# A change to a kernel

A Trainium2 kernel in raw Bass. Each change is traced through the code before it is run; then its result is given, and at the end why.

## The inputs

From the reference program:

~~~python
D_MODEL = 1024
BATCH = 1
SEQ = 256
DEPTH = 2
GRID_W = 64
N_MIXERS = 2
NORM_EPS = 1e-6
ROPE_THETA = 10000.0
RET_HEADS = 4
RET_DK = 256
RET_DV = 512
RET_QK = RET_HEADS * RET_DK
RET_V = RET_HEADS * RET_DV
RET_CHUNK = 128
ATT_HEADS = 8
ATT_KV_HEADS = 2
ATT_HD = 128
ATT_GROUP = ATT_HEADS // ATT_KV_HEADS
ATT_Q = ATT_HEADS * ATT_HD
ATT_KV = ATT_KV_HEADS * ATT_HD
Q_BLOCK = 128
D_FF = 2816
N_EXPERTS = 8
TOP_K = 2
D_FF_EXPERT = 3584
kernel_name = 'hybrid_retention_gqa_moe_adaln_encoder'
_drawn_inputs = setup_inputs
def setup_inputs(seed: int = 0) -> dict:
    key = jax.random.key(seed)
    ks = iter(jax.random.split(key, 40))
    D = D_MODEL
    def nrm(shape, scale):
        return jax.random.normal(next(ks), shape, jnp.float32) * scale
    def gain(n):
        return 1.0 + nrm((n,), 0.02)
    a = 5.0 + jnp.arange(RET_HEADS, dtype=jnp.float32)
    base_logit = jnp.log(2.0 ** a - 1.0)
    inp = {}
    inp['x'] = nrm((BATCH, SEQ, D), 1.0)
    inp['c'] = nrm((BATCH, D), 1.0)
    inp['l0_ada_w'] = nrm((D, 6 * D), 0.5 * D ** -0.5)
    inp['l0_ada_b'] = nrm((6 * D,), 0.01)
    inp['l0_norm1_g'] = gain(D)
    inp['l0_norm2_g'] = gain(D)
    inp['l0_ret_w_in'] = nrm((D, 2 * RET_QK + 2 * RET_V), D ** -0.5)
    inp['l0_ret_decay_logit'] = base_logit[None, :] + nrm((2, RET_HEADS), 0.01)
    inp['l0_ret_gn_g'] = gain(RET_V)
    inp['l0_ret_w_out'] = nrm((RET_V, D), RET_V ** -0.5)
    inp['l0_ffn_w_gate'] = nrm((D, D_FF), D ** -0.5)
    inp['l0_ffn_w_up'] = nrm((D, D_FF), D ** -0.5)
    inp['l0_ffn_w_down'] = nrm((D_FF, D), D_FF ** -0.5)
    inp['l1_ada_w'] = nrm((D, 6 * D), 0.5 * D ** -0.5)
    inp['l1_ada_b'] = nrm((6 * D,), 0.01)
    inp['l1_norm1_g'] = gain(D)
    inp['l1_norm2_g'] = gain(D)
    inp['l1_attn_w_qkv'] = nrm((D, ATT_Q + 2 * ATT_KV), D ** -0.5)
    inp['l1_attn_q_norm_g'] = gain(ATT_HD)
    inp['l1_attn_k_norm_g'] = gain(ATT_HD)
    inp['l1_attn_w_out'] = nrm((ATT_Q, D), ATT_Q ** -0.5)
    inp['l1_moe_w_router'] = nrm((D, N_EXPERTS), D ** -0.5)
    inp['l1_moe_b_router'] = nrm((N_EXPERTS,), 0.01)
    inp['l1_moe_w_gate'] = nrm((N_EXPERTS, D, D_FF_EXPERT), D ** -0.5)
    inp['l1_moe_w_up'] = nrm((N_EXPERTS, D, D_FF_EXPERT), D ** -0.5)
    inp['l1_moe_w_down'] = nrm((N_EXPERTS, D_FF_EXPERT, D), D_FF_EXPERT ** -0.5)
    inp['final_ada_w'] = nrm((D, 2 * D), 0.5 * D ** -0.5)
    inp['final_ada_b'] = nrm((2 * D,), 0.01)
    inp['final_norm_g'] = gain(D)
    return inp
def setup_inputs(seed=0):
    import zlib
    import numpy as np
    out = dict(_drawn_inputs(seed))
    spreads = {}
    factors = {'l0_ada_b': 3.97,
     'l0_norm1_g': 5.802,
     'l0_norm2_g': 5.995,
     'l0_ret_gn_g': 6.686,
     'l1_ada_b': 4.733,
     'l1_norm1_g': 8.0,
     'l1_norm2_g': 18.632,
     'l1_attn_q_norm_g': 8.0,
     'l1_attn_k_norm_g': 8.0,
     'l1_moe_b_router': 29.209,
     'final_ada_b': 4.39,
     'final_norm_g': 7.756}
    for name, (base, spread) in spreads.items():
        noise = np.random.default_rng([zlib.crc32(name.encode()), seed]).standard_normal(out[name].shape)
        drawn = base * np.exp(spread * noise) if base else spread * noise
        out[name] = jnp.asarray(drawn.astype(out[name].dtype))
    for name, factor in factors.items():
        out[name] = (out[name] * factor).astype(out[name].dtype)
    return out
~~~

## The kernel

This version passes the check below. Parts that the changes do not touch are left out, as marked.

~~~python
from contextlib import ExitStack
import numpy as np
import concourse.bass as bass
from concourse import mybir
P = 128
D = 1024
SEQ = 256
TT = SEQ // P
KT = D // P
GRID_W = 64
RH, RDK, RDV = 4, 256, 512
RQK, RV = RH * RDK, RH * RDV
# ... lines 13 to 35 left out
N_FF = FF // FCH
# ... lines 37 to 52 left out
AC = 512
AK = KT // 2
A_IN = 8
A_FIN = A_IN
A_L1 = A_FIN + 4
A_FF = A_L1
A_AT = A_FF + N_FF - 1
A_END = A_AT + 2
# ... lines 61 to 71 left out
def shape_constants():
# ... lines 73 to 75 left out
    c[:, C_TRI:C_TRI + P] = np.triu(np.ones((P, P)), 1)
# ... lines 77 to 81 left out
        for half in range(2):
# ... lines 83 to 98 left out
def encoder(nc, x, l0_ada_w, l0_ada_b, l0_norm2_g, l0_ret_w_in, l0_ret_decay_logit,
            l0_ret_gn_g, l0_ret_w_out, l0_ffn_w_gate, l0_ffn_w_up, l0_ffn_w_down, l1_ada_w, l1_ada_b,
            l1_norm1_g, l1_norm2_g, l1_attn_w_qkv, l1_attn_q_norm_g, l1_attn_k_norm_g, l1_attn_w_out,
            l1_moe_w_router, l1_moe_b_router, l1_moe_w_gate, l1_moe_w_up, l1_moe_w_down,
# ... lines 103 to 109 stand in the diff
        def sb(name, shape, dt=F32):
            o = top[0]
            n = int(np.prod(shape))
            top[0] = o + (n + 7) // 8 * 8
            return at(name, shape, o, dt)
        def sem(name):
            return ctx.enter_context(nc.semaphore(name))
        stage = sb("stage", [RING, UW])
        lo = at("lo", [RING, UW], 0, F32R)
        hi = sb("hi", [HRING, UW], F32R)
        ada_at = top[0]
# ... lines 121 to 127 stand in the diff
        vecs = at("vecs", [4, KT], mods_at)
        pm = at("pm", [4, KT], mods_at + 4 * KT)
        xr = at("xr", [TT, D], mods_at + 3 * D)
        xs = sb("xs", [TT, D])
        h_at = top[0]
        hs = sb("hs", [TT, D])
        gn = at("gn", [RV], h_at)
        g_at = top[0]
        normg = sb("normg", [D])
        ropet = at("ropet", [3, 256], g_at)
        xT1 = at("xT1", [AK, SEQ], g_at)
# ... lines 139 to 147 stand in the diff
        decln = sb("decln", [2 * RH])
        gstat = sb("gstat", [8, 6])
        gmv = sb("gmv", [8, 2])
        groot = sb("groot", [8])
        grstd = sb("grstd", [8])
        comb = sb("comb", [TT, E])
# ... lines 154 to 159 stand in the diff
        squares = at("squares", [TT, D], R + 28 * KW)
        pre_w = [at(f"pre_w{i}", [KT, 2, HALF], R + 32 * i * KW) for i in range(2)]
# ... lines 162 to 168 left out
        yT_hi = at("yT_hi", [2 * KT, SEQ], R + 16 * KW, F32R)
        yT_lo = at("yT_lo", [2 * KT, SEQ], R + 32 * KW, F32R)
# ... lines 171 to 176 stand in the diff
        faT_hi = at("faT_hi", [2, SEQ], R + 20 * KW, F32R)
        faT_lo = at("faT_lo", [2, SEQ], R + 22 * KW, F32R)
# ... lines 179 to 233 left out
        assert base + 4 * (R + 64 * KW) <= nc.sbuf_usable_end, (base + 4 * (R + 64 * KW), nc.sbuf_usable_end)
        bank = ctx.enter_context(nc.psum_tensor("bank", [P, 8, 512], F32))
# ... lines 236 to 241 stand in the diff
        iota = cst[:, C_IOTA:C_IOTA + P]
        eps = cst[:, C_EPS:C_EPS + 1]
# ... lines 244 to 259 left out
        xT_out = sem("xT_out")
        h0_hi = sem("h0_hi")
# ... lines 262 to 267 stand in the diff
        const_in = sem("const_in")
        x_in = [sem(f"x_in{t}") for t in range(TT)]
# ... lines 270 to 351 left out
        e_hi = sem("e_hi")
        e_lo = sem("e_lo")
# ... lines 354 to 366 stand in the diff
        y_sent = sem("y_sent")
        y_go = sem("y_go")
# ... lines 369 to 404 left out
        def _(sp):
            sp.sem_inc(w_used, RING)
            for i in range(2):
                sp.sem_inc(a_free[i], 1)
            sp.sem_inc(a_sum, 2)
            sp.sem_inc(a_out, 1)
            sp.sem_inc(proj_out, 3)
            sp.sem_inc(y_sent, 1)
            sp.sem_inc(scale_done, 1)
            sp.sem_inc(h_ready, TT)
            sp.sem_inc(tr_done, 4)
            sp.sem_inc(hT_hi_done, 4)
            sp.sem_inc(hT_done, 4)
            sp.sem_inc(g_tr, 1)
# ... lines 419 to 429 left out
            def load_ada(c, half, w, bias, col, more=0):
                sp.wait_ge(a_free[half], c + 1 + more)
                sp.dma_start(ada_w[:, half], rows(w)[:, AK * half:AK * half + AK, bass.ds(col, AC)]).then_inc(a_load[half], 16)
                if half == 0:
                    sp.dma_start(ada_b[0:1, :], bias.unsqueeze(0)[:, bass.ds(col, AC)]).then_inc(a_load[half], 16)
# ... lines 435 to 450 left out
            sp.sem_inc(w_load[0], 16)
# ... lines 452 to 459 left out
            for u in range(4, 2 * N_IN):
                load_in(u)
                for a in ((u - 6,) if 6 <= u < 8 else (u - 8,) if 10 <= u else ()):
                    load_ada(a // 2, a % 2, l0_ada_w, l0_ada_b, 2 * D + (a // 2) * AC)
# ... lines 464 to 466 left out
            def load_fin(i):
                load_ada(A_FIN + i // 2, i % 2, final_ada_w, final_ada_b, (i // 2) * AC)
# ... lines 469 to 484 left out
            def load_dense(it, q):
                b = U_FF + 2 + 3 * q
                cols = bass.ds(it * (2 * FCH) + (q + 1) * FCH, FCH)
                load_pair(b, 0, cols, it * 6)
                load_pair(b + 1, 4, cols, it * 6)
                load(b + 2, fd_v[:, bass.ds(it * 4 + 2 * q, 2), :], it * 6)
            load_dense(0, 0)
            load_ada(A_FF, 0, l1_ada_w, l1_ada_b, 0)
            load_dense(0, 1)
            load_ada(A_FF, 1, l1_ada_w, l1_ada_b, 0)
            load_ada(A_FF + 1, 0, l1_ada_w, l1_ada_b, AC)
            with sp.Fori(0, (N_FF - 1) // 2 - 1) as it:
                for q in range(2, 4):
                    load_dense(it, q)
                    load_ada(A_FF + q - 1, 1, l1_ada_w, l1_ada_b, it * (2 * AC) + (q - 1) * AC, it * 2)
                    load_ada(A_FF + q, 0, l1_ada_w, l1_ada_b, it * (2 * AC) + q * AC, it * 2)
            load(U_QKV - 1, fd_v[:, 2 * (N_FF - 1):2 * N_FF, :])
            for k in range(6):
                if k == 3:
                    load_ada(A_AT - 1, 1, l1_ada_w, l1_ada_b, (A_AT - 1 - A_L1) * AC)
# ... lines 505 to 509 left out
            def load_gate_up(e, b, col, more):
                for m, wv in ((0, mg_v), (2, mu_v)):
                    for g in range(2):
                        load(b + m + g, wv[e, :, 4 * g:4 * g + 4, col] if isinstance(e, int) else
                             wv[bass.ds(e, 1), :, 4 * g:4 * g + 4, col].rearrange("a p k n -> p (a k) n"), more)
            def load_down(e, b, kt, more):
                for g in range(2):
                    ks = bass.ds(kt + 2 * g, 2)
                    load(b + g, md_v[e, :, ks, :] if isinstance(e, int) else
# ... lines 519 to 525 left out
            for half in range(2):
                load_ada(A_AT, half, l1_ada_w, l1_ada_b, (A_AT - A_L1) * AC)
            chunks(0, 0, 1, 4)
            load_ada(A_AT + 1, 0, l1_ada_w, l1_ada_b, (A_AT + 1 - A_L1) * AC)
            chunks(0, 0, 4, 5)
            load_ada(A_AT + 1, 1, l1_ada_w, l1_ada_b, (A_AT + 1 - A_L1) * AC)
# ... lines 532 to 544 left out
        def _(pool):
# ... lines 546 to 555 left out
            def rotate(x1, x2, co, si, shape, tmp, last):
# ... lines 557 to 561 left out
                nc.gpsimd.tensor_tensor(x1, ta, tb, ALU.subtract)
# ... lines 563 to 619 left out
            pool.wait_ge(y_zero, 32)
            with pool.Fori(1, passes) as w:
# ... lines 622 to 628 stand in the diff
                pool.wait_ge(g_tr, w)
                pool.wait_ge(snext_done, w * 2 - 1)
                pool.sem_inc(grow_free, 1)
# ... lines 632 to 636 left out
                pool.sem_inc(y_go, 1)
# ... lines 638 to 643 left out
                pool.sem_inc(y_sent, 1)
                nc.gpsimd.tensor_copy(sidx[:, 0:1], snext[:, 0:1]).then_inc(sidx_done, 1)
            pool.wait_ge(g_tr, passes)
            pool.sem_inc(grow_free, 1)
            pool.wait_ge(scale_done, 5)
            m = pool.value_load(meta[0:1, 2 * N_TAB + 1:2 * N_TAB + 2], min_val=0, max_val=3) * UNITS_ITEM
            for t in range(TT):
                for r, dst_ap in enumerate((moe[:, t, :], ysec[t][:, :])):
                    pool.wait_ge(w_used, m + (RING + U_END - 36 + 6 * (2 * t + r)))
                    pool.sem_inc(y_go, 1)
# ... lines 654 to 659 left out
        def _(act):
# ... lines 661 to 665 left out
            def high(b, more=0, occ=0):
                act.wait_ge(w_load[b % RING], 32 * (b // RING + 1) + occ * 32)
                if b not in (U_FF + 1, U_QKV + 1):
                    act.wait_ge(w_used, RING + b - HRING + 1 + more)
                nc.scalar.copy(hi_of(b), stage[:, b % RING, :]).then_inc(hi_done, 1)
# ... lines 671 to 676 stand in the diff
                if s != 3 and tiles[0] == 0:
                    nc.scalar.activation(warm[:, s:s + 1], eps, ACT.Sqrt)
                for t in tiles:
                    if after[t]:
                        act.wait_ge(resid, after[t])
                    nc.scalar.activation((squares1 if s == 1 else squares)[:, t, :], xs[:, t, :], ACT.Square,
                                         accum_out=ssq[:, t:t + 1]).then_inc(s_link, 1)
                n_link[0] += len(tiles)
                for i, t in enumerate(tiles):
                    act.wait_ge(s_link, n_link[0] - len(tiles) + 1 + i)
                    nc.scalar.activation(root[:, t:t + 1], ssq[:, t:t + 1], ACT.Sqrt, scale=1.0 / D, bias=eps).then_inc(root_done, 1)
            def high_T(s, tiles=(0, 1)):
                for i in range(2 * tiles[0], 2 * tiles[-1] + 2):
                    act.wait_ge(tr_done, 4 * s + i + 1)
                    t, g = i // 2, i % 2
                    nc.scalar.copy(hT_hi[:, 4 * g:4 * g + 4, t * P:(t + 1) * P],
# ... lines 693 to 697 left out
            for t in range(TT):
                act.wait_ge(x_in[t], 16)
                nc.scalar.activation(bank[:, 5:7, :].rearrange("p b n -> p (b n)"), xs[:, t, :], ACT.Square,
                                     accum_out=ssq[:, t:t + 1]).then_inc(s_link, 1)
                n_link[0] += 1
                act.wait_ge(s_link, n_link[0])
                nc.scalar.activation(root[:, t:t + 1], ssq[:, t:t + 1], ACT.Sqrt, scale=1.0 / D, bias=eps).then_inc(root_done, 1)
            for t in range(TT):
                act.wait_ge(p_rstd, t + 1)
                nc.scalar.activation(xr[:, t, :], xs[:, t, :], ACT.Copy, scale=rstd[:, t:t + 1]).then_inc(xr_done, 1)
            act.wait_ge(xr_tr, 1)
            for n, b in enumerate((5, 6, 3, 7)):
                nc.scalar.copy((xT0, xT1)[n // 2][:, 2 * (n % 2):2 * (n % 2) + 2, :],
# ... lines 711 to 719 left out
            def take_chunk(cc):
                act.wait_ge(w_used, RING + U_RET + in_ends(cc) + 1)
                for t in range(TT):
                    src = bank[:, PAIRS[cc % 3][t], :]
                    if cc < 8:
                        ins = nc.scalar.copy(proj[:, cc, t, :], src)
# ... lines 726 to 728 left out
            def q_take(h):
# ... lines 730 to 732 left out
                nc.scalar.copy(rqk[h][:, 0], bank[:, 4 if h else 7, :].rearrange("p (k n) -> p k n", k=2)).then_inc(qT_done, 1)
            def k_take(h):
                act.wait_ge(qk_tr, 2 * h + 2)
                nc.scalar.copy(rqk[h][:, 1], bank[:, 5 if h else 0, :].rearrange("p (k n) -> p k n", k=2)).then_inc(kT_done, 1)
# ... lines 737 to 740 left out
            nc.scalar.copy(hi[:, 0, 0:UW // 2], stage[:, 0, 0:UW // 2]).then_inc(hi_half, 1)
            act.wait_ge(w_load[0], 32)
            nc.scalar.copy(hi[:, 0, UW // 2:UW], stage[:, 0, UW // 2:UW]).then_inc(hi_done, 1)
# ... lines 744 to 747 left out
            for u in range(4, 2 * N_IN + 1):
# ... lines 749 to 754 left out
                if u >= 14 and u % 2 == 0:
                    c = (u - 12) // 2
                    ada_take(c, mod_at(2 * D + c * AC))
# ... lines 758 to 775 left out
            def y_take(h):
                act.wait_ge(y_done, 2 * h + 2)
                act.wait_ge(st_done, 2 * h + 2)
                for t in range(TT):
                    nc.scalar.copy(proj[:, 4 + h, t, :], bank[:, (7, 2)[t], :]).then_inc(yraw_done, 1)
            def y_high(h):
                for t in range(TT):
                    act.wait_ge(y_tr, 2 * h + t + 1)
                    nc.scalar.copy(yT_hi[:, 4 * h:4 * h + 4, t * P:(t + 1) * P],
                                   bank[:, 4 + t, :].rearrange("p (k n) -> p k n", k=4)).then_inc(yT_hi_done, 1)
            ada_take(A_IN - 1, mod_at(2 * D + (A_IN - 1) * AC))
# ... lines 787 to 806 left out
            def fin_take(a):
                if a:
                    act.wait_ge(row_out, 16 * a)
# ... lines 810 to 818 stand in the diff
            fin_take(2)
            def half_square(t, n):
# ... lines 821 to 824 left out
            for t in range(TT):
# ... lines 826 to 828 left out
                nc.scalar.activation(root[:, t:t + 1], gstat[:, t, 1:2], ACT.Sqrt, scale=1.0 / D,
                                     bias=gstat[:, 4 + t, 0:1]).then_inc(root_done, 1)
                high_T(1, (t,))
            def f_silu_step(cc):
                act.wait_ge(w_used, RING + U_FF + 2 if isinstance(cc, int) and cc == 0 else cc * 3 + (RING + U_FF + 1))
                act.wait_ge(f_act, cc)
                nc.scalar.activation(fsil[:, :, :], bank[:, 0:2, 0:FCH], ACT.Silu).then_inc(f_silu, 1)
            def f_high_act(cc, dst=faT_hi):
                act.wait_ge(f_tr, cc + 1)
                nc.scalar.copy(dst[:, :, :], bank[:, 2, :].rearrange("p (k n) -> p k n", k=2)).then_inc(f_hi, 1)
            def f_chunk(it, q, pair):
# ... lines 840 to 845 stand in the diff
                    ada_take(A_FF + q - 2, mod_at(it * (2 * AC) + (q - 2) * AC), it * 2)
                f_high_act(cc - 1)
                high(b + 2, it * 6, it)
            f_chunk(0, 0, False)
            fin_take(3)
            f_chunk(0, 1, False)
            with act.Fori(1, (N_FF - 1) // 2) as it:
# ... lines 853 to 858 stand in the diff
            high(U_QKV + 1)
            ada_take(A_AT - 2, mod_at((A_AT - 2 - A_L1) * AC))
# ... lines 861 to 869 left out
            def aq_take(i):
                act.wait_ge(aq_tr, i + 1)
                dst_ap = akT[:, :, :] if i == 0 else aqT[:, 2 * i - 2:2 * i, :]
                nc.scalar.copy(dst_ap, bank[:, AQ_BANK[i], :].rearrange("p (k n) -> p k n", k=2)).then_inc(aq_out, 1)
# ... lines 874 to 882 left out
            def pT_take(h):
# ... lines 884 to 886 left out
                nc.scalar.copy(probT[:, h % 2], bank[:, 6, :].rearrange("p (k n) -> p k n", k=2)).then_inc(at_pT, 1)
            def o_take(h):
                act.wait_ge(at_o, h + 1)
                nc.scalar.copy(oT_hi[:, h, :], bank[:, O_BANK[h], 0:SEQ]).then_inc(o_hi, 1)
            def high_o(k):
                b = U_AOUT + k
                act.wait_ge(w_load[b % RING], 32 * (b // RING + 1))
                nc.scalar.copy(hi_o(k), stage[:, b % RING, :]).then_inc(hi_done, 1)
            def qkv_copy(i):
                n = QKV_ORDER[i]
                act.wait_ge(w_used, RING + U_QKV + 2 * i + 2)
                for t in range(TT):
                    nc.scalar.copy(qkv[:, t, n * CB:(n + 1) * CB], bank[:, QKV_BANK[i][t], :]).then_inc(qkv_out, 1)
# ... lines 900 to 922 left out
            ada_take(A_AT - 1, mod_at((A_AT - 1 - A_L1) * AC))
# ... lines 924 to 929 left out
            for h in range(AH):
# ... lines 931 to 939 left out
                if h == 4:
                    act.wait_ge(r_in, 32)
                    nc.scalar.copy(wr_hl[:, :, 0:E], wr[:, :, :]).then_inc(r_w, 1)
# ... lines 943 to 946 left out
            def copy_rows(t):
                act.wait_ge(h_ready, 2 * 3 + t + 1)
                act.dma_start(h_dram[t * P:(t + 1) * P, :], hs[:, t, :]).then_inc(hrow_out, 16)
                nc.scalar.copy(hh[:, t, :], hs[:, t, :]).then_inc(hh_done, 1)
            def high_e(b, more=0, occ=0):
                act.wait_ge(w_load[b % RING], 32 * (b // RING + 1) + occ * 32)
                nc.scalar.copy(hi_e(b), stage[:, b % RING, :]).then_inc(hi_done, 1)
# ... lines 954 to 969 left out
            def take_gathered(w):
                act.wait_ge(gath, w * 2 + 1)
                nc.scalar.copy(hg_hi[:, :, :], bank[:, 6:8, :].rearrange("p b (k n) -> p (b k) n", k=4)).then_inc(hg_hi_done, 1)
            def take_rows(w):
                act.wait_ge(g_tr, w + 1)
                act.wait_ge(w_used, w * UNITS_ITEM + (RING + U_MOE - 4))
                nc.scalar.copy(hg_hi[:, :, :], bank[:, 6:8, :].rearrange("p b (k n) -> p (b k) n", k=4)).then_inc(hg_hi_done, 1)
            def take_index(w, first=False):
                act.wait_ge(put_tr, w + 1)
                if first:
                    nc.scalar.copy(ix[:, 0:24], bank[:, 3, 0:24]).then_inc(put_done, 1)
                else:
                    act.wait_ge(gidx_done, w)
                    act.wait_ge(snext_done, w * 2)
                    nc.scalar.copy(ix[:, 0:9], bank[:, 3, 0:9]).then_inc(put_done, 1)
# ... lines 985 to 988 left out
            def e_high_act(n, dst=eaT_hi):
                act.wait_ge(e_tr, n + 1)
                nc.scalar.copy(dst[:, :, :], bank[:, 2, :].rearrange("p (k n) -> p k n", k=4)).then_inc(e_hi, 1)
            def take_down(n):
                act.wait_ge(dn_w, n + 1)
                cols = slice(n * CB, (n + 1) * CB)
                nc.scalar.copy(dn_hi[:, cols], dnw[n][:, :]).then_inc(dn_hi_done, 1)
            def take_out(w, used):
                act.wait_ge(w_used, used)
                act.wait_ge(y_sent, w)
                nc.scalar.copy(yout[:, :], bank[:, 4:6, :].rearrange("p b n -> p (b n)")).then_inc(dn_out, 1)
# ... lines 1000 to 1021 left out
            for j in range(2, N_EC - 1):
                chunk(U_MOE - 2 + 6 * j, j, 0, 0)
                if j > 3:
                    ada_take(A_AT + j - 4, mod_at((A_AT + j - 4 - A_L1) * AC))
# ... lines 1026 to 1055 left out
            nc.scalar.copy(ix[:, 30:31], bank[:, 3, SEQ:SEQ + 1])
            nc.scalar.copy(put[:, 0:SEQ], bank[:, 3, 0:SEQ]).then_inc(put_done, 1)
# ... lines 1058 to 1068 left out
        def _(dve):
# ... lines 1070 to 1073 left out
                dve.wait_ge(v_link, n_link[0])
            def low(b, more=0):
# ... lines 1076 to 1082 stand in the diff
                acc = ada_acc[:, c % 2, :]
                for j in range(AK):
                    k = AK * half + j
                    ins = nc.vector.scalar_tensor_tensor(out=acc, in0=ada_w[:, half, j, :], scalar=cact[:, k:k + 1],
                                                         in1=acc if k else ada_b[:, :], op0=ALU.mult, op1=ALU.add)
                    if k < KT - 1:
                        ins.then_inc(a_step, 1)
                        dve.wait_ge(a_step, (KT - 1) * c + k + 1 + more * (KT - 1))
# ... lines 1091 to 1096 stand in the diff
                dve.wait_ge(g_in, 16 * s)
                if took:
                    dve.wait_ge(a_out, 1 + took)
                nc.vector.scalar_tensor_tensor(out=m[:, 1, :], in0=m[:, 1, :], scalar=1.0, in1=normg[:, :],
                                               op0=ALU.add, op1=ALU.mult).then_inc(scale_done, 1)
            def norm(s, after=(0, 0)):
# ... lines 1103 to 1111 left out
                for t in range(TT):
# ... lines 1113 to 1115 left out
                    link(nc.vector.reciprocal(rstd[:, t:t + 1], root[:, t:t + 1]))
                    nc.vector.scalar_tensor_tensor(out=hs[:, t, :], in0=hs[:, t, :], scalar=rstd[:, t:t + 1],
                                                   in1=m[:, 0, :], op0=ALU.mult, op1=ALU.add).then_inc(h_ready, 1)
            def low_T(s, tiles=(0, 1)):
                for i in range(2 * tiles[0], 2 * tiles[-1] + 2):
                    dve.wait_ge(hT_hi_done, 4 * s + i + 1)
                    t, g = i // 2, i % 2
                    nc.vector.tensor_tensor(hT_lo[:, 4 * g:4 * g + 4, t * P:(t + 1) * P],
                                            bank[:, 4 + i, :].rearrange("p (k n) -> p k n", k=4),
                                            hT_hi[:, 4 * g:4 * g + 4, t * P:(t + 1) * P].bitcast(F32),
                                            ALU.subtract).then_inc(hT_done, 1)
            def residual(s, order, used):
                m = mods[:, s % 2, 2]
                for (n, t, src), u in zip(order, used):
                    cols = slice(n * CB, (n + 1) * CB)
                    if u is None:
# ... lines 1132 to 1162 left out
            def low_pre(half, k):
                j = AK * half + k
                dve.wait_ge(h0_hi, j + 1)
                nc.vector.tensor_tensor(hT_lo[:, j, :], yT[:, k, :], hT_hi[:, j, :].bitcast(F32),
                                        ALU.subtract).then_inc(h0_done, 1)
            dve.wait_ge(c_act, 1)
            pre(0, range(0, 1))
            for t in range(TT):
                dve.wait_ge(root_done, t + 1)
                ins = nc.vector.reciprocal(rstd[:, t:t + 1], root[:, t:t + 1])
# ... lines 1173 to 1175 left out
            nc.vector.tensor_tensor(lo[:, 0, 0:UW // 2], stage[:, 0, 0:UW // 2], hi[:, 0, 0:UW // 2].bitcast(F32), ALU.subtract)
            dve.wait_ge(hi_done, 1)
            nc.vector.tensor_tensor(lo[:, 0, UW // 2:UW], stage[:, 0, UW // 2:UW], hi[:, 0, UW // 2:UW].bitcast(F32),
                                    ALU.subtract).then_inc(lo_done, 1)
# ... lines 1180 to 1203 left out
            for u in range(6, 2 * N_IN):
                low(U_RET + u)
                if u < 8:
                    ada(0, u - 6)
# ... lines 1208 to 1212 left out
                elif u < 7 + 2 * A_IN:
                    ada((u - 7) // 2, (u - 7) % 2)
            def fin(i):
                ada(A_FIN + i // 2, i % 2)
# ... lines 1217 to 1233 left out
            def gate(i):
# ... lines 1235 to 1238 left out
                link(nc.vector.tensor_scalar(y, y, gmv[:, i, 0:1], grstd[:, i:i + 1], ALU.subtract, ALU.mult))
                nc.vector.tensor_tensor(g, y, g, ALU.mult).then_inc(gated, 1)
            def low_y(i):
# ... lines 1242 to 1244 left out
                nc.vector.tensor_tensor(yT_lo[:, 4 * h:4 * h + 4, t * P:(t + 1) * P],
                                        bank[:, 4 + t, :].rearrange("p (k n) -> p k n", k=4),
                                        yT_hi[:, 4 * h:4 * h + 4, t * P:(t + 1) * P].bitcast(F32),
                                        ALU.subtract).then_inc(yT_done, 1)
# ... lines 1249 to 1274 left out
            low(U_ROUT + 3)
            fin(2)
# ... lines 1277 to 1284 stand in the diff
            low(U_ROUT + 7)
            low(U_FF)
# ... lines 1287 to 1296 left out
            def seam_shift(s, t):
                dve.wait_ge(root_done, 2 * s + t + 1)
                link(nc.vector.reciprocal(rstd[:, t:t + 1], root[:, t:t + 1]))
                for n in range(2):
                    cols = slice(n * CB, (n + 1) * CB)
                    nc.vector.scalar_tensor_tensor(out=hs[:, t, cols], in0=hs[:, t, cols], scalar=rstd[:, t:t + 1],
# ... lines 1303 to 1329 left out
            def f_low_act(cc, dst=faT_lo, part=faT_hi):
                dve.wait_ge(f_hi, cc + 1)
                nc.vector.tensor_tensor(dst[:, :, :], bank[:, 2, :].rearrange("p (k n) -> p k n", k=2),
                                        part[:, :, :].bitcast(F32), ALU.subtract).then_inc(f_lo, 1)
            def f_units(it, q, between=None):
                b = U_FF + 2 + 3 * q
                cc = it * 2 + 1 + q
                low(b, it * 6)
                f_mul(cc - 1)
                if between is not None:
                    between()
                low(b + 1, it * 6)
                f_low_act(cc - 1)
# ... lines 1343 to 1349 stand in the diff
            f_units(0, 1)
            ada_slot(0, 1)
            last = (N_FF - 1) // 2 - 1
            with dve.Fori(1, last) as it:
                for q in range(2):
                    f_units(it, q)
                    ada_slot(it, q)
            f_units(last, 0)
            ada_slot(last, 0)
            scale(2, A_L1 + 4)
# ... lines 1360 to 1365 stand in the diff
            low(U_QKV + 1)
            def seam_scale(s, t, after):
# ... lines 1368 to 1386 left out
            def ada_step(c, k):
# ... lines 1388 to 1390 left out
                if k == 0:
                    dve.wait_ge(a_sum, c + 1)
                acc = ada_acc[:, c % 2, :]
# ... lines 1394 to 1398 left out
                else:
                    ins.then_inc(a_acc, 1)
                    dve.wait_ge(a_acc, c + 1)
                if k % AK == AK - 1:
                    dve.sem_inc(a_free[half], 1)
# ... lines 1404 to 1408 left out
            def head_rope(first, m, tab, ready):
# ... lines 1410 to 1420 left out
                nc.vector.tensor_tensor(x[:, :, :, 0, :], c[:, :, :, 0, :], sn[:, :, :, 1, :], ALU.subtract)
# ... lines 1422 to 1428 left out
            def low_o(k):
                b = U_AOUT + k
                dve.wait_ge(hi_done, b + 1)
                nc.vector.tensor_tensor(lo[:, b % RING, :], stage[:, b % RING, :], hi_o(k).bitcast(F32),
                                        ALU.subtract).then_inc(lo_done, 1)
            low(U_QKV + 2)
            for k in range(2):
                ada_step(A_AT - 1, k)
            low(U_QKV + 3)
            for k in range(2, 5):
                ada_step(A_AT - 1, k)
# ... lines 1440 to 1447 left out
            for k in range(5, KT):
                ada_step(A_AT - 1, k)
# ... lines 1450 to 1466 left out
            def o_low(h):
                dve.wait_ge(o_hi, h + 1)
                nc.vector.tensor_tensor(oT_lo[:, h, :], bank[:, O_BANK[h], 0:SEQ], oT_hi[:, h, :].bitcast(F32),
                                        ALU.subtract).then_inc(o_lo, 1)
# ... lines 1471 to 1490 left out
            scale(3, A_AT)
# ... lines 1492 to 1495 left out
            nc.vector.tensor_tensor(wr_hl[:, :, E:2 * E], wr[:, :, :], wr_hl[:, :, 0:E].bitcast(F32), ALU.subtract).then_inc(r_w, 1)
# ... lines 1497 to 1518 left out
            def rows_low(t):
                dve.wait_ge(hh_done, t + 1)
                nc.vector.tensor_tensor(hl[:, t, :], hs[:, t, :], hh[:, t, :].bitcast(F32), ALU.subtract).then_inc(hl_done, 1)
            def low_e(b, more=0):
                dve.wait_ge(hi_done, b + 1 + more)
                nc.vector.tensor_tensor(lo[:, b % RING, :], stage[:, b % RING, :], hi_e(b).bitcast(F32),
                                        ALU.subtract).then_inc(lo_done, 1)
# ... lines 1526 to 1550 left out
            nc.vector.tensor_tensor(rsm[:, :, 4, 0:1], rsm[:, :, 1, 1:2], rsm[:, :, 1, 0:1], ALU.subtract).then_inc(r_d, 1)
# ... lines 1552 to 1573 left out
            def low_rows(w):
                dve.wait_ge(hg_hi_done, w + 1)
                nc.vector.tensor_tensor(hg_lo[:, :, :], bank[:, 6:8, :].rearrange("p b (k n) -> p (b k) n", k=4),
                                        hg_hi[:, :, :].bitcast(F32), ALU.subtract).then_inc(hg_lo_done, 1)
            def e_low_act(n, dst=eaT_lo, part=eaT_hi):
                dve.wait_ge(e_hi, n + 1)
                nc.vector.tensor_tensor(dst[:, :, :], bank[:, 2, :].rearrange("p (k n) -> p k n", k=4),
                                        part[:, :, :].bitcast(F32), ALU.subtract).then_inc(e_lo, 1)
# ... lines 1582 to 1603 left out
            def low_down(n):
                dve.wait_ge(dn_hi_done, n + 1)
                cols = slice(n * CB, (n + 1) * CB)
                nc.vector.tensor_tensor(dn_lo[:, cols], dnw[n][:, :], dn_hi[:, cols].bitcast(F32),
                                        ALU.subtract).then_inc(dn_done, 1)
# ... lines 1609 to 1643 left out
            for j in range(2, N_EC - 1):
                b, i = U_MOE - 2 + 6 * j, 4 * (j - 2)
                low_e(b)
                ada_step(A_AT + (i) // KT, (i) % KT)
                e_mul(j - 1, RING + b - 2)
                low_e(b + 1)
                ada_step(A_AT + (i + 1) // KT, (i + 1) % KT)
                low_e(b + 2)
                low_e(b + 3)
                ada_step(A_AT + (i + 2) // KT, (i + 2) % KT)
                e_low_act(j - 1)
                low_e(b + 4)
                ada_step(A_AT + (i + 3) // KT, (i + 3) % KT)
# ... lines 1657 to 1721 left out
        def _(pe):
            mm = nc.tensor.matmul
            def ada_sum(c, more=0):
# ... lines 1725 to 1730 stand in the diff
            def turn(s, tiles=(0, 1), halves=None):
                for i in range(2 * tiles[0], 2 * tiles[-1] + 2):
                    t, g = i // 2, i % 2
                    if halves is not None and g == 0:
# ... lines 1735 to 1741 left out
            def three(dst_ap, a_hi, a_lo, w_hi, w_lo, first, last):
                mm(dst_ap, a_hi, w_hi, start=first, stop=False)
                mm(dst_ap, a_hi, w_lo, start=False, stop=False)
                return mm(dst_ap, a_lo, w_hi, start=False, stop=last)
# ... lines 1746 to 1750 left out
            def product(b, more, nk, k0, lhs_hi, lhs_lo, dsts, first, last, hT_from=None, tell=False, each=None, between=None):
                h, l = unit(b, nk, more)
                for t, dst_ap in enumerate(dsts):
                    if t and between is not None:
                        between()
                    if hT_from is not None:
                        pe.wait_ge(hT_done, 4 * hT_from + 2 * t + k0 // 4 + 1)
                    for k in range(nk):
                        if t == 0 and each is not None:
# ... lines 1760 to 1767 left out
            def sum_pre(half):
                pe.wait_ge(p_acc, half + 1)
                for j in range(2 * AK):
                    ins = mm(bank[:, COL_BANK[half], j:j + 1], pre_sum(half)[:, j // AK, (j % AK) * P:(j % AK + 1) * P],
                             ones[:, 0:1], start=True, stop=True)
# ... lines 1773 to 1804 left out
            for u in range(2 * N_IN):
# ... lines 1806 to 1811 left out
                if u == 8:
                    ada_sum(0)
                if u >= 11 and u % 2:
                    ada_sum((u - 9) // 2)
            def scores(h):
# ... lines 1817 to 1820 left out
                for jt in range(TT):
                    for k in range(2):
                        ins = mm(bank[:, 6, jt * SEQ:(jt + 1) * SEQ], rqk[h][:, 1, k, jt * P:(jt + 1) * P],
                                 rqk[h][:, 0, k, :], start=(k == 0), stop=(k == 1))
                ins.then_inc(sc_done, 1)
            def values(h):
# ... lines 1827 to 1830 left out
                for t in range(TT):
                    for jt in range(TT):
                        ins = mm(bank[:, (7, 2)[t], :], dec[:, h, jt * SEQ + t * P:jt * SEQ + (t + 1) * P],
# ... lines 1834 to 1880 left out
            out_unit(2)
            turn_y(3)
# ... lines 1883 to 1892 stand in the diff
            def f_gate_up(b, more, cc, hT_from=None):
                pe.wait_ge(f_act, cc)
# ... lines 1895 to 1903 left out
            def f_down(b, more, cc, first, last, lhs=(faT_hi, faT_lo), between=None):
                pe.wait_ge(f_lo, cc + 1)
                h, l = unit(b, 2, more)
                for t in range(TT):
                    if t and between is not None:
# ... lines 1909 to 1930 left out
            f_turn(0)
# ... lines 1932 to 1938 stand in the diff
            f_down(U_FF + 4, 0, 0, True, False)
            f_turn(1)
            f_chunk(U_FF + 5, 0, 2, False, A_FF)
            with pe.Fori(1, (N_FF - 1) // 2 - 1) as it:
                for q in range(2):
                    f_chunk(U_FF + 2 + 3 * q, it * 6, it * 2 + 1 + q, False, A_FF + q - 1, it * 2)
# ... lines 1945 to 1951 stand in the diff
                product(U_QKV + k, 0, 4, 4 * kg, hT_hi, hT_lo, [bank[:, QKV_BANK[i][t], :] for t in range(TT)],
                        kg == 0, kg == 1)
            def qkv_half(k, t, between=None):
# ... lines 1955 to 1957 left out
                for j in range(4):
                    if j == 3 and between is not None:
# ... lines 1960 to 1972 left out
            def a_scores(h):
                if h >= 2:
                    pe.wait_ge(at_exp, 2 * h - 2)
                for t in range(TT):
                    ins = mm(bank[:, 4 + h % 2, t * SEQ:(t + 1) * SEQ], aqT[:, h, t * P:(t + 1) * P],
# ... lines 1978 to 1988 left out
            def a_values(h):
# ... lines 1990 to 1993 left out
                for k in range(TT):
                    ins = mm(bank[:, O_BANK[h], 0:SEQ], qkv[:, k, vo:vo + AHD], probT[:, h % 2, k, :],
# ... lines 1996 to 2027 left out
            ada_sum(A_AT - 1)
            qkv_half(5, 1)
            for h in range(AH):
# ... lines 2031 to 2037 left out
                if h == 1:
                    pe.wait_ge(a_out, 1 + A_AT)
# ... lines 2040 to 2062 left out
            for t in range(TT):
                pe.wait_ge(hT_done, 4 * 3 + 2 * t + 2)
                tok = slice(t * P, (t + 1) * P)
                for k in range(KT):
                    mm(bank[:, t, 0:2 * E], hT_hi[:, k, tok], wr_hl[:, k, :], start=(k == 0), stop=False)
                    ins = mm(bank[:, t, 0:2 * E], hT_lo[:, k, tok], wr_hl[:, k, :], start=False, stop=(k == KT - 1))
# ... lines 2069 to 2071 left out
            mm(bank[:, 2, 0:8], tri, rsm[:, 0, 8, :], start=True, stop=True)
            mm(bank[:, 2, 8:16], tri, rsm[:, 1, 8, :], start=True, stop=False)
            mm(bank[:, 2, 8:16], ones, rsm[:, 0, 8, :], start=False, stop=True)
            mm(bank[:, 2, 16:24], ones, rsm[:, 0, 8, :], start=True, stop=False)
            mm(bank[:, 2, 16:24], ones, rsm[:, 1, 8, :], start=False, stop=True).then_inc(r_rank, 1)
            def gather(w):
                pe.wait_ge(pick_done, w + 1)
                for part, b0 in ((hh, 6), (hl, 4)):
                    for k in range(KT):
                        for t in range(TT):
                            ins = mm(bank[:, b0 + k // 4, (k % 4) * P:(k % 4 + 1) * P], part[:, t, k * P:(k + 1) * P],
# ... lines 2083 to 2089 left out
            def index_rows(w):
                pe.wait_ge(pick_done, w + 2)
                for t in range(TT):
                    ins = mm(bank[:, 3, 0:9], pick_next[:, t, :].bitcast(F32), tokv[:, t, 0:9], start=(t == 0), stop=(t == TT - 1))
                ins.then_inc(put_tr, 1)
            def turn_pick(ready):
# ... lines 2096 to 2098 left out
                for t in range(TT):
                    ins = mm(bank[:, 3, SEQ:SEQ + 1], pick[:, t, :].bitcast(F32), tokv[:, t, 9:10], start=(t == 0), stop=(t == TT - 1))
# ... lines 2101 to 2133 left out
            def scatter():
                pe.wait_ge(put_done, extra + (E + 1))
                for n in range(2):
                    pe.wait_ge(dn_done, n + 1)
                    cols = slice(n * CB, (n + 1) * CB)
                    for t in range(TT):
                        mm(bank[:, (6, 4)[t] + n, :], put[:, t * P:(t + 1) * P], dn_hi[:, cols], start=True, stop=False)
                        mm(bank[:, (6, 4)[t] + n, :], put[:, t * P:(t + 1) * P], dn_lo[:, cols], start=False, stop=True).then_inc(scat, 1)
# ... lines 2142 to 2196 left out
            pe.wait_ge(a_out, 1 + A_END)
# ... lines 2198 to 2246 left out
~~~

## The check

Each version is built for the chip and then run in the instruction-level simulator with its race detector on. The run must end, and the outputs must be finite and agree with the reference within bounds. A version can fail by a data race, a semaphore race, a deadlock, NaN or inf, wrong values, a read of memory that it has not written, or a refusal by the build. The simulator fills memory that was never written with NaN and refuses most reads of bytes that still belong to an earlier tile. The race detector takes semaphore waits and drains, with what follows from them, as order. Queue order serves between TensorE's matmuls and transposes, except in the row-tile case below; on another engine it does not order a compute instruction's write after an earlier compute instruction's read, whatever the distance. It also counts as data races, when nothing orders them, two engines on one PSUM bank and 32-partition quadrant, reads included; two matmuls from different row tiles of one tiling mode into one bank and quadrant; and two Pool instructions in which different Q7 cores both read or both write the same 16 partitions, the cores being counted from each operand's start partition. A wait on an engine's compute instruction covers its earlier compute instructions. Most reads of SBUF or PSUM bytes last written under another tensor's name are refused, padding included.

## Change 1, to the kernel above

~~~diff
--- before.py
+++ after.py
@@ -103,7 +103,7 @@
             final_ada_w, final_ada_b, final_norm_g, consts, dist, columns, out):
     ctx = ExitStack()
     with ctx:
-        base = (nc.sbuf_base + 31) // 32 * 32
+        base = (nc.sbuf_base + 31) // 32 * 32 + 64
         top = [0]
         def at(name, shape, offset, dt=F32):
             return nc.alloc_sbuf_tensor_at(name, [P] + shape, dt, offset=base + 4 * offset)
@@ -121,7 +121,9 @@
         ada_w = sb("ada_w", [2, AK, AC])
         xT0 = at("xT0", [AK, SEQ], ada_at)
         ada_b = sb("ada_b", [AC])
+        acc_at = top[0]
         ada_acc = sb("ada_acc", [2, AC])
+        ada_lo = at("ada_lo", [2, AC], acc_at, F32R)
         m_at = top[0]
         mods_at = top[0]
         mods = sb("mods", [2, 3, D])
@@ -139,9 +141,8 @@
         rqk = [None] * RH
         cst = sb("cst", [C_N])
         cact = sb("cact", [KT])
-        ssq = sb("ssq", [TT])
-        root = sb("root", [TT])
-        rstd = sb("rstd", [TT])
+        nstat = sb("nstat", [3, TT])
+        ssq, root, rstd = (nstat[:, i, :] for i in range(3))
         warm = sb("warm", [8])
         declog = sb("declog", [2 * RH])
         decexp = sb("decexp", [2 * RH])
@@ -154,6 +155,7 @@
         meta = sb("meta", [2 * N_TAB + 8], I32)
         R = top[0]
         KW = 256
+        assert (base + 4 * R) % 128 == 64
         hT_hi = at("hT_hi", [KT, SEQ], R, F32R)
         hT_lo = at("hT_lo", [KT, SEQ], R + 8 * KW, F32R)
         squares1 = at("squares1", [TT, D], R)
@@ -171,6 +173,9 @@
         yT = at("yT", [AK, SEQ], R + 28 * KW)
         finrow = at("finrow", [AC], R + 62 * KW)
         hi_f = at("hi_f", [UW], R + 48 * KW, F32R)
+        fin_hi = at("fin_hi", [AC], R + 58 * KW, F32R)
+        ones_r = at("ones_r", [P], R + 60 * KW, F32R)
+        ada_hi = at("ada_hi", [2, AC], R + 48 * KW, F32R)
         halfsq = at("halfsq", [CB], R + 56 * KW)
         fsil = at("fsil", [TT, FCH], R + 16 * KW)
         fact = at("fact", [TT, FCH], R + 18 * KW)
@@ -236,6 +241,11 @@
         fin_dram = nc.dram_tensor("fin_rows", [1, 2 * D], F32, kind="Internal").ap()
         h_dram = nc.dram_tensor("h_rows", [SEQ, D], F32, kind="Internal").ap()
         y_dram = nc.dram_tensor("y_rows", [2 * SEQ, D], F32, kind="Internal").ap()
+        def split_count(c, more=0):
+            dense = c >= A_FF or not isinstance(more, int)
+            return c - A_FIN - (1 if dense else -1) + more
+        def high_sum(c, more=0):
+            return ada_hi[:, c % 2, :] if c >= A_FF or not isinstance(more, int) else fin_hi[:, :]
         ident = cst[:, C_ID:C_ID + P]
         ones = cst[:, C_ONE:C_ONE + P]
         tri = cst[:, C_TRI:C_TRI + P]
@@ -262,6 +272,8 @@
         h0_done = sem("h0_done")
         table_in = sem("table_in")
         a_acc = sem("a_acc")
+        a_hi = sem("a_hi")
+        a_lo = sem("a_lo")
         a_step = sem("a_step")
         a_sum = sem("a_sum")
         a_out = sem("a_out")
@@ -354,13 +366,11 @@
         dn_hi_done = sem("dn_hi_done")
         dn_done = sem("dn_done")
         scat = sem("scat")
-        moe_add = sem("moe_add")
         stored = sem("stored")
         hrow_out = sem("hrow_out")
         gidx_done = sem("gidx_done")
         grow_in = sem("grow_in")
         g_tr = sem("g_tr")
-        put_seen = sem("put_seen")
         grow_free = sem("grow_free")
         y_zero = sem("y_zero")
         y_out = sem("y_out")
@@ -622,7 +632,6 @@
                 e = pool.value_load(meta[0:1, bass.ds(w, 1)], min_val=0, max_val=E - 1)
                 pool.wait_ge(put_done, w)
                 pool.wait_ge(sidx_done, w)
-                pool.sem_inc(put_seen, 1)
                 nc.gpsimd.tensor_copy(snext[:, 0:1], ix[:, bass.ds(e, 1)]).then_inc(snext_done, 1)
                 nc.gpsimd.tensor_copy(gidx[:, 0:1], ix[:, 8:9]).then_inc(gidx_done, 1)
                 pool.wait_ge(gidx_done, w)
@@ -671,6 +680,9 @@
             def ada_take(c, dst_ap, more=0):
                 act.wait_ge(a_sum, 2 + c + 1 + more)
                 nc.scalar.copy(dst_ap, bank[:, 3, :]).then_inc(a_out, 1)
+            def ada_high(c, more=0):
+                act.wait_ge(a_acc, c + 1 + more)
+                nc.scalar.copy(high_sum(c, more), ada_acc[:, c % 2, :]).then_inc(a_hi, 1)
             def mod_at(col):
                 return mods[:, :, :, :].rearrange("p a b d -> p (a b d)")[:, bass.ds(col, AC)]
             def norm(s, after=(0, 0), tiles=(0, 1)):
@@ -810,9 +822,12 @@
                 ada_take(A_FIN + a, finrow[:, :])
                 act.wait_ge(a_out, 1 + A_FIN + a + 1)
                 act.dma_start(fin_dram[0:1, a * AC:(a + 1) * AC], finrow[0:1, :]).then_inc(row_out, 16)
+            nc.scalar.copy(ones_r[:, :], ones)
+            ada_high(A_FIN)
             high(U_ROUT + 6)
+            fin_take(0)
+            ada_high(A_FIN + 1)
             high(U_ROUT + 7)
-            fin_take(0)
             high(U_FF)
             high(U_FF + 1)
             fin_take(1)
@@ -840,6 +855,8 @@
                 b = U_FF + 2 + 3 * q
                 cc = it * 2 + 1 + q
                 high(b, it * 6, it)
+                if pair:
+                    ada_high(A_FF + q - 2, it * 2)
                 f_silu_step(cc - 1)
                 high(b + 1, it * 6, it)
                 if pair:
@@ -853,6 +870,7 @@
                 f_chunk(it, 0, True)
                 f_chunk(it, 1, True)
             high(U_QKV - 1)
+            ada_high(A_AT - 2)
             f_silu_step(N_FF - 1)
             high(U_QKV)
             f_high_act(N_FF - 1, faT2_hi)
@@ -1076,7 +1094,11 @@
                 dve.wait_ge(hi_done, b + 1 + more)
                 nc.vector.tensor_tensor(lo[:, b % RING, :], stage[:, b % RING, :],
                                         hi_of(b).bitcast(F32), ALU.subtract).then_inc(lo_done, 1)
-            def ada(c, half, more=0):
+            def ada_low(c, more=0):
+                dve.wait_ge(a_hi, split_count(c, more))
+                nc.vector.tensor_tensor(ada_lo[:, c % 2, :], ada_acc[:, c % 2, :], high_sum(c, more).bitcast(F32),
+                                        ALU.subtract).then_inc(a_lo, 1)
+            def ada(c, half, more=0, split=None):
                 dve.wait_ge(a_load[half], (32, 16)[half] * (c + 1) + more * (32, 16)[half])
                 if half == 0:
                     dve.wait_ge(a_sum, c + 1 + more)
@@ -1091,6 +1113,8 @@
                     else:
                         ins.then_inc(a_acc, 1)
                         dve.wait_ge(a_acc, c + 1 + more)
+                    if split is not None and j == 1:
+                        ada_low(split, more)
                 dve.sem_inc(a_free[half], 1)
             def scale(s, took):
                 m = mods[:, s % 2]
@@ -1277,8 +1301,10 @@
             low(U_ROUT + 4)
             low_y(6)
             low_y(7)
+            ada_low(A_FIN)
             fin(3)
             low(U_ROUT + 5)
+            ada_low(A_FIN + 1)
             fin(4)
             low(U_ROUT + 6)
             fin(5)
@@ -1343,7 +1369,7 @@
                 low(b + 2, it * 6)
             def ada_slot(it, q):
                 ada(A_FF + q - 1, 1, it * 2)
-                ada(A_FF + q, 0, it * 2)
+                ada(A_FF + q, 0, it * 2, A_FF + q - 1)
             f_units(0, 0, between=lambda: fin(6))
             fin(7)
             ada(A_FF, 0)
@@ -1360,6 +1386,7 @@
             f_units(last, 1)
             ada(A_AT - 2, 1)
             low(U_QKV - 1)
+            ada_low(A_AT - 2)
             f_mul(N_FF - 1)
             low(U_QKV)
             f_low_act(N_FF - 1, faT2_lo, faT2_hi)
@@ -1725,6 +1752,11 @@
                 pe.wait_ge(a_acc, c + 1 + more)
                 pe.wait_ge(a_out, c + 1 + more)
                 mm(bank[:, 3, :], ones, ada_acc[:, c % 2, :], start=True, stop=True).then_inc(a_sum, 1)
+            def ada_split_sum(c, more=0):
+                pe.wait_ge(a_lo, split_count(c, more))
+                pe.wait_ge(a_out, c + 1 + more)
+                mm(bank[:, 3, :], ones_r[:, :], high_sum(c, more), start=True, stop=False)
+                mm(bank[:, 3, :], ones_r[:, :], ada_lo[:, c % 2, :], start=False, stop=True).then_inc(a_sum, 1)
             def keep_busy(n, b):
                 for _ in range(n):
                     mm(bank[:, b, 0:P], ones, ident, start=True, stop=True)
@@ -1883,10 +1915,10 @@
             pe.wait_ge(st_done, 2 * RH)
             pe.wait_ge(yraw_done, 2 * RH)
             out_unit(3)
-            ada_sum(A_FIN)
+            ada_split_sum(A_FIN)
             out_unit(4)
             out_unit(5)
-            ada_sum(A_FIN + 1)
+            ada_split_sum(A_FIN + 1)
             out_unit(6)
             ada_sum(A_FIN + 2)
             out_unit(7)
@@ -1932,7 +1964,7 @@
             def f_chunk(b, more, cc, first, c, a=0):
                 f_gate_up(b, more, cc)
                 f_down(b + 2, more, cc - 1, first, False)
-                ada_sum(c, a)
+                ada_split_sum(c, a)
                 f_turn(cc)
             f_gate_up(U_FF + 2, 0, 1)
             ada_sum(A_FIN + 3)
@@ -1945,7 +1977,7 @@
             f_chunk(U_QKV - 7, 0, N_FF - 2, False, A_AT - 3)
             f_gate_up(U_QKV - 4, 0, N_FF - 1)
             f_down(U_QKV - 2, 0, N_FF - 2, False, False, between=lambda: f_turn(N_FF - 1))
-            ada_sum(A_AT - 2)
+            ada_split_sum(A_AT - 2)
             f_down(U_QKV - 1, 0, N_FF - 1, False, True, lhs=(faT2_hi, faT2_lo))
             def qkv_unit(k):
                 i, kg = k // 2, k % 2
~~~

### Trace

1. Hunks in order.
 - `base` grows by 64 bytes. `ada_lo` is an F32R name over `ada_acc`. `nstat` replaces `ssq`, `root` and `rstd`. An alignment assert on `R` is added.
 - `fin_hi` (R+58KW), `ones_r` (R+60KW) and `ada_hi` (R+48KW, the offset of `hi_f`) are new F32R names.
 - `split_count` and `high_sum` choose a wait value and a buffer.
 - Semaphores `a_hi` and `a_lo` are added; `moe_add` and `put_seen` go, with one Pool increment.
 - ACT gains `ada_high`, a copy into `ones_r`, a reordered `fin_take(0)`, and calls in `f_chunk` and after `high(U_QKV - 1)`.
 - DVE gains `ada_low`, the `split` argument of `ada`, and calls after `low_y(7)`, `low(U_ROUT + 5)`, in `ada_slot` and after `low(U_QKV - 1)`.
 - PE gains `ada_split_sum` into bank 3, replacing `ada_sum` at A_FIN, A_FIN+1, in `f_chunk` and at A_AT-2.

2. Constants. `A_FIN = 8`, `A_L1 = A_FF = 12`. `fsil` of [2, FCH] at 16KW ends where `fact` begins at 18KW, which fits FCH = 256, so N_FF = 2816/256 = 11, A_AT = 22 and `last` = 10//2 - 1 = 4.

3. Layout. Three 2-element tensors, each padded to 8 floats, become one of 6 padded to 8. That saves 64 bytes, which the added 64 in `base` gives back, so the end is unmoved. `nc.sbuf_base` and many sizes are left out, so the assert's remainder cannot be formed here. `fin_hi` covers 58 to 60KW, `ones_r` half of the next KW, `finrow` starts at 62KW and `halfsq` ends at 58KW: no overlap among these.

4. Who writes `ones_r` before PE reads it? `nc.scalar.copy(ones_r[:, :], ones)` has no increment, but `ada_high(A_FIN)` follows on ACT and increments `a_hi`. DVE waits for that, then increments `a_lo`, on which PE waits. A wait on a later ACT instruction covers the earlier one, so the chain closes.

5. Legality. ACT and DVE write F32R tiles in SBUF; both matmul operands are F32R; the output is 512 fp32, one bank, as the Trainium skill's PSUM page allows. The first matmul has `start=True`, the second `start=False`, so the high and low parts accumulate. `pe.wait_ge(a_out, c + 1 + more)` keeps the previous ACT read of bank 3 ahead.

6. The two final-row sums. `split_count(8)` = 8 - 8 + 1 = 1 and `split_count(9)` = 2. ACT's first two `ada_high` calls make `a_hi` 1 and 2. Does `ada_high(9)` overwrite `fin_hi` too soon? `fin_take(0)` stands before it and waits `a_sum` ≥ 2+8+1 = 11, after both matmuls of sum 8. Could the reorder lock? ACT needs `a_acc` ≥ 9, then PE's sum 8 after `out_unit(3)`; DVE's `low(U_ROUT + 3)` and `ada_low(A_FIN)` precede `fin(3)`, which yields `a_acc` 10. No cycle appears.

7. All increments of `a_hi`. Two from step 6. `act.Fori(1, 5)` runs it = 1..4 with q = 0, 1, and `ada_high(A_FF + q - 2, it * 2)` handles chunks 10+2=12 up to 11+8=19: eight increments. `ada_high(A_AT - 2)` handles 20: one. The total over the kernel is 11. Chunk 12 raises it to 3, 13 to 4, 18 to 9, 19 to 10, 20 to 11.

8. PE waits. `f_chunk(..., A_FF)` uses c = 12, more = 0: dense, 12 - 8 - 1 = 3. In `pe.Fori(1, 4)`, c = 11 + q with a loop value `it * 2`, not an int, so dense holds: it=1, q=0 gives 11 - 8 - 1 + 2 = 4 (chunk 13); it=3, q=1 gives 12 - 9 + 6 = 9 (chunk 18). Then A_AT-3 = 19 gives 10 and A_AT-2 = 20 gives 11. All agree, and buffer parity c % 2 is kept by adding even amounts.

9. DVE waits. `ada_slot(0, 1)` calls `ada(A_FF + 1, 0, 0, A_FF)`: split 12, int 0, dense by `c >= A_FF`, value 3, `ada_hi[:, 0]`. In `dve.Fori(1, last)`, it = 1..3: split 11 + q with a non-int more, values 4 up to 9, as PE. So far each matches.

10. The peeled trip. `ada_slot(last, 0)` runs outside the Fori with the Python int 4. It calls `ada(A_FF + q, 0, it * 2, A_FF + q - 1)`, so split = 11 and more = 8, a plain int. Does `dense = c >= A_FF or not isinstance(more, int)` hold? 11 >= 12 is false, and 8 is an int, so dense is False. `split_count(11, 8)` = 11 - 8 + 1 + 8 = 12, where chunk 19 needs 10. `high_sum(11, 8)` likewise gives `fin_hi` in place of `ada_hi[:, 1]`.

11. Can `a_hi` reach 12? By step 7 it ends at 11 at most. The eleventh increment itself needs `a_acc` ≥ 21, which DVE raises only in `ada(A_AT - 2, 1)`, after the stuck wait. So `a_hi` stands at 10 at most while DVE waits for 12. The wait sits in the `j == 1` branch of `ada`, unconditionally traced. PE then waits for `a_lo` ≥ 10, which DVE never sends, and ACT and SP stall behind.

12. Anything earlier? `ada_hi` shares bytes with `hi_f`. The first `ada_high(12)` follows `f_silu_step(0)` on ACT in the earlier `f_chunk(0, 1, False)`, which waits `w_used` for RING + U_FF + 2, so PE has finished unit U_FF+1 if that is what `hi_f` holds. Reuse of `ada_hi[:, 0]` by chunk 14 follows `ada_take` of chunk 12 on ACT, which waits for its sum. `high(U_QKV + 1)` might rewrite `hi_f` before sum 20, but `hi_of` is left out and the stall comes first.

13. Removed `put_seen` and `moe_add`: no printed wait names them, and only the one increment is shown going. The left-out lines can not be checked.

14. Weighing. The early splits look ordered, and the loop trips count correctly. The peeled DVE trip asks for an `a_hi` value that no execution can supply, on every schedule. The forecast is that the vector engine hangs in the last dense trips and the run never ends.

Verdict before the run: it deadlocks (chance of passing: 3 in 100).

### Result

The version deadlocked.

~~~text
DeadlockException: Deadlock detected!
simulate(): machine quiescent with 8 timeline(s) still parked — deadlock:
  Core 0: DVE waits for ACT, ACT waits for PE, PE waits for DVE.
  The program has branches, so an instruction said to be still to come may never run.
  Core 0: DVE is stuck at I-3078 (TensorTensor, kernel.py:1099): a_hi (Sem143) is 10 and must be >= 12. ACT I-1637 (TensorCopy, kernel.py:685) adds 1 on each pass of its loop, and ACT is stuck in that loop at I-7460; 2 more instructions would add to it.
  Core 0: ACT is stuck at I-7460 (FusedRegOps, just before kernel.py:682): a_sum (Sem146) is 21 and must be >= 22. PE I-5596 (Matmult, kernel.py:1759) would add 1, but comes 2 instructions after I-5594, where PE is stuck; 4 more instructions would add to it.
  Core 0: PE is stuck at I-5594 (EventSemaphore, just before kernel.py:1758): a_lo (Sem144) is 9 and must be >= 10. DVE I-3078 (TensorTensor, kernel.py:1099) would add 1, but DVE is stuck at it; 1 more instruction would add to it.
  Core 0: SP is stuck at I-7398 (FusedRegOps, just before kernel.py:442): a_free0 (Sem113) is 21 and must be >= 22. DVE I-3083 (EventSemaphore, just before kernel.py:1124) would add 1, but comes 3 instructions after I-3078, where DVE is stuck; 3 more instructions would add to it.
  Core 0: PL is stuck at I-1141 (DMACopy, kernel.py:598): scale_done (Sem160) is 2 and must be >= 3. DVE I-3086 (TensorScalarPtr, kernel.py:1124) would add 1, but comes 5 instructions after I-3078, where DVE is stuck;
~~~

## Trying a fix

Step 10 holds: `ada_slot(last, 0)` makes DVE demand `a_hi` 12 at 10. Both helpers must judge `c + more`, giving 10 and `ada_hi[:, 1]`. Step 12's worry is left open, since `hi_of` is left out: `f_tr` precedes sum 20, so in case `high(U_QKV + 1)` writes the bytes of `ada_hi`, the patch puts `ada_take(A_AT - 2)` before it.

~~~diff
--- before.py
+++ after.py
@@ -243,8 +243,8 @@
         y_dram = nc.dram_tensor("y_rows", [2 * SEQ, D], F32, kind="Internal").ap()
         def split_count(c, more=0):
-            dense = c >= A_FF or not isinstance(more, int)
+            dense = not isinstance(more, int) or c + more >= A_FF
             return c - A_FIN - (1 if dense else -1) + more
         def high_sum(c, more=0):
-            return ada_hi[:, c % 2, :] if c >= A_FF or not isinstance(more, int) else fin_hi[:, :]
+            return ada_hi[:, c % 2, :] if not isinstance(more, int) or c + more >= A_FF else fin_hi[:, :]
         ident = cst[:, C_ID:C_ID + P]
         ones = cst[:, C_ONE:C_ONE + P]
@@ -875,6 +875,6 @@
             high(U_QKV)
             f_high_act(N_FF - 1, faT2_hi)
+            ada_take(A_AT - 2, mod_at((A_AT - 2 - A_L1) * AC))
             high(U_QKV + 1)
-            ada_take(A_AT - 2, mod_at((A_AT - 2 - A_L1) * AC))
             norm(2, (6, 8), (0,))
             high_T(2, (0,))
~~~

The peeled call now waits for 11 - 8 - 1 + 8 = 10, which ACT has already supplied, and reads `ada_hi[:, 1]`; every other call keeps its value. Taking sum 20 first orders PE's read before `high(U_QKV + 1)`. That sum needs nothing from `high(U_QKV + 1)`, so no cycle is added. The remaining risk is a left-out tenant of the bytes of `ada_hi`, `fin_hi` or `ones_r`, or a left-out use of a removed semaphore. Chance of passing: 82 in 100.

The patched version passed the check.

The pass confirms the wait value and the buffer. The patched version was not run on a chip. The swap before `high(U_QKV + 1)` rests on the left-out `hi_of`, so it may be more order than needed; it gives up that copy's chance to run before sum 20. "Both helpers must judge `c + more`" is too strong: a split with `more` already added, handed to `ada_low` without a second `more`, also gives 10.

## Why change 1 failed

A chunk's number is `c + more`, so a rule that tells the dense chunks from the final-row ones by number has to test that sum where `more` is a plain int. The new test asked for `c` alone or for the type of `more`, and `ada_slot` lowers its base below `A_FF`. Before the change the printed counts only added `c` and `more`, so a peeled trip and a loop trip agreed.

A chip would hang too: the Trainium skill's page on hangs lists an unsatisfiable set of semaphore waits as a cause (not run).

The trace in hindsight. The trace's forecast was right, and steps 10 and 11 decided it.

Step 12 is false where it says "`f_silu_step(0)` on ACT in the earlier `f_chunk(0, 1, False)`". That call has `cc` = 2 and runs `f_silu_step(1)`; `f_silu_step(0)` belongs to `f_chunk(0, 0, False)`, earlier still.

Step 12 also guesses what `hi_f` holds, and its worry about `high(U_QKV + 1)` stays open in the printed lines, where `hi_of` is left out. Step 2 infers FCH; the required 12 fits its `last` = 4. Step 3's assert could not be formed, and the build got past it. The wrong buffer named in step 10 is gone from the patched version.

To carry over. When a helper decides by the type or value of a base index plus an offset, evaluate it for every peeled trip of a loop, where the offset becomes a plain int, and compare the wait with the increments that exist.
